# A change to a kernel

A Trainium2 kernel in Tile for eight cores. Each change is traced through the code before it is run; then its result is given, and at the end why.

## The inputs

From the reference program:

~~~python
D_MODEL = 1024
BATCH = 1
SEQ = 1024
DEPTH = 1
D_HEAD = 64
A_WIDTH = D_MODEL // 4
B_HEADS = (D_MODEL // 2) // D_HEAD
B_WIDTH = B_HEADS * D_HEAD
C_WIDTH = D_MODEL // 4
D_MIX = A_WIDTH + B_WIDTH + C_WIDTH
SPLIT_SIZES = (A_WIDTH, A_WIDTH, A_WIDTH,
               B_WIDTH, B_WIDTH, B_WIDTH,
               C_WIDTH, C_WIDTH)
IN_COLS = sum(SPLIT_SIZES)
DILATED_BRANCHES = ((128, 1), (512, 4), (2048, 16))
BLK = 128
NUM_BUCKETS = 32
MAX_DISTANCE = 2048
SHORT_CONV = 3
CONFORMER_CONV = 31
FFN_CONV = 3
D_FF = ((8 * D_MODEL // 3 + 127) // 128) * 128
EPS = 1e-6
NEG = -1e30
kernel_name = 'hybrid_shortconv_dilatedattn_conformer_trunk'
_drawn_inputs = setup_float32
def setup_float32(seed: int = 0) -> dict:
    key = jax.random.key(0)
    ks = jax.random.split(key, 20)
    f32 = jnp.float32
    def nrm(k, shape, scale):
        return jax.random.normal(k, shape, f32) * scale
    return {
        'x': nrm(ks[0], (BATCH, SEQ, D_MODEL), 1.0),
        'norm_mix_g': 1.0 + nrm(ks[1], (DEPTH, D_MODEL), 0.02),
        'w_in': nrm(ks[2], (DEPTH, D_MODEL, IN_COLS), D_MODEL ** -0.5),
        'conv_a_w': nrm(ks[3], (DEPTH, SHORT_CONV, A_WIDTH), SHORT_CONV ** -0.5),
        'conv_c_w': nrm(ks[4], (DEPTH, CONFORMER_CONV, C_WIDTH), CONFORMER_CONV ** -0.5),
        'conv_c_b': nrm(ks[5], (DEPTH, C_WIDTH), 0.02),
        'ln_c_g': 1.0 + nrm(ks[6], (DEPTH, C_WIDTH), 0.02),
        'ln_c_b': nrm(ks[7], (DEPTH, C_WIDTH), 0.02),
        'out_norm_g': 1.0 + nrm(ks[8], (DEPTH, D_MIX), 0.02),
        'w_out': nrm(ks[9], (DEPTH, D_MIX, D_MODEL), D_MIX ** -0.5),
        'norm_ffn_g': 1.0 + nrm(ks[10], (DEPTH, D_MODEL), 0.02),
        'w_up': nrm(ks[11], (DEPTH, D_MODEL, 2 * D_FF), D_MODEL ** -0.5),
        'conv_f_w': nrm(ks[12], (DEPTH, FFN_CONV, 2 * D_FF), FFN_CONV ** -0.5),
        'w_down': nrm(ks[13], (DEPTH, D_FF, D_MODEL), D_FF ** -0.5),
        'rel_bias': nrm(ks[14], (NUM_BUCKETS, B_HEADS), 0.5),
        'final_g': 1.0 + nrm(ks[15], (D_MODEL,), 0.02),
    }
def setup_float32(seed=0):
    import zlib
    import numpy as np
    out = dict(_drawn_inputs(seed))
    spreads = {}
    factors = {'conv_c_b': 3.675,
     'ln_c_g': 5.919,
     'ln_c_b': 7.292,
     'out_norm_g': 3.947,
     'norm_ffn_g': 5.157,
     'final_g': 2.867}
    for name, (base, spread) in spreads.items():
        noise = np.random.default_rng([zlib.crc32(name.encode()), seed]).standard_normal(out[name].shape)
        drawn = base * np.exp(spread * noise) if base else spread * noise
        out[name] = __import__('jax').numpy.asarray(drawn.astype(out[name].dtype))
    for name, factor in factors.items():
        out[name] = (out[name] * factor).astype(out[name].dtype)
    return out
def setup_inputs():
    return {k: jnp.asarray(v).astype(jnp.bfloat16) for k, v in setup_float32(0).items()}
~~~

## The kernel

This version passes the check below. Parts that the changes do not touch are left out, as marked.

~~~python
import math
import ml_dtypes
import numpy as np
import concourse.bass as bass
import concourse.tile as tile
from concourse import mybir
from concourse.libnrt import PhysicalAddress, get_dma_mask_from_physical, logical_to_physical_core_id
BF = mybir.dt.bfloat16
F32 = mybir.dt.float32
AF = mybir.ActivationFunctionType
ALU = mybir.AluOpType
AX = mybir.AxisListType
NEG = -1e30
EPS = 1e-6
S = 1024
D = 1024
DFF = 2816
L1, L3 = 383, 255
def input_shard_spec():
    return {}
def _bucket(dist):
    d = np.maximum(dist, 1).astype(np.float32)
    large = 16 + (np.log(d / np.float32(16)) / np.float32(math.log(128.0)) * np.float32(16)).astype(np.int32)
    large = np.minimum(large, 31)
    return np.where(dist < 16, dist, large)
def _onehots():
    cols = []
    for dil in (1, 4):
        m = np.arange(L1)
        for rel in (255 - m, m - 127):
            cols.append((rel, (rel >= 0) & (rel <= 128), dil))
    m = np.arange(L1)
    m3 = np.arange(L3)
    for rel in (127 - m3, m3 - 127):
        cols.append((rel, (rel >= 0) & (rel % 2 == 0), 8))
    out = []
    for rel, ok, dil in cols:
        b = _bucket(np.maximum(rel, 0) * dil)
        a = np.zeros((33, rel.size), np.float32)
        for c in range(rel.size):
            if ok[c]:
                a[b[c], c] = 1.0
            else:
                a[32, c] = NEG
        out.append(a)
    return out
def _consts():
    ident = np.eye(128, dtype=np.float32)
    p = np.arange(128)
    i32 = (p[:, None] % 32 == np.arange(32)[None]).astype(np.float32)
    i16 = (p[:, None] % 16 == np.arange(16)[None]).astype(np.float32)
    m2 = (p[:, None] // 32 == np.arange(4)[None]).astype(np.float32)
    m3 = (p[:, None] // 16 == np.arange(8)[None]).astype(np.float32)
    return np.concatenate(
        [ident, -ident[::-1], i32, i16, m2, m3], axis=1
    ).astype(ml_dtypes.bfloat16)
def kernel(tc, ins, outs):
# ... lines 58 to 64 left out
    oh = _onehots()[::2]
    oh.append(np.zeros((33, -sum(a.shape[1] for a in oh) % 128), np.float32))
    ohw = sum(a.shape[1] for a in oh)
    oh_t = nc.inline_tensor(np.concatenate(oh, axis=1).astype(ml_dtypes.bfloat16), name="c_oh")
    cst_t = nc.inline_tensor(_consts(), name="c_cst")
    hm = np.ones((8, 128), np.float32)
    hm[0] = 0
    hm_t = nc.inline_tensor(hm, name="c_hm")
    scr = nc.dram_tensor("c_scr", [1, ohw], BF)
    I32 = mybir.dt.int32
    scv = nc.dram_tensor("c_scv", [S, 64], BF)
    pid = nc.sync.partition_id()
    from contextlib import ExitStack
    with ExitStack() as st:
        pool = st.enter_context(tc.sbuf_pool(name="main", bufs=1))
        psum = st.enter_context(tc.psum_pool(name="ps", bufs=6))
        psacc = st.enter_context(tc.psum_pool(name="psacc", bufs=1))
        early_cm = ExitStack()
        early = early_cm.enter_context(tc.sbuf_pool(name="early", bufs=1))
        def PS(shape, dt=F32, name="ps"):
            return psum.tile(shape, dt, name=name, tag="ps")
        MS = mybir.EngineType
        ms1 = ExitStack()
        ms1.enter_context(tc.manual_schedule(engines={MS.PE, MS.Activation, MS.DVE, MS.Pool, MS.SP}))
        rb = pool.tile([33, 1], BF, name="rb")
        nc.vector.memset(rb[32:33, :], 1.0)
        xts = []
        xT = early.tile([128, 8, 32 + S], BF, name="xT")
        vec = early.tile([70, 128], BF, name="vec")
        vecb = early.tile([28, 128], BF, name="vecb")
        cfl = pool.tile([44, 3, 128], BF, name="cf")
        VO = {}
        rows = [0, 0]
        def vrow(eng, which, nm, src, n):
            t = (vec, vecb)[which]
            r = rows[which]
            eng.dma_start(out=t[r : r + n, :], in_=src)
            VO[nm] = (which, r)
            rows[which] += n
        wqkv = early.tile([128, 8, 192], BF, name="wqkv")
        oht = early.tile([33, ohw], BF, name="oht")
        idn = pool.tile([128, 316], BF, name="idn")
        A23 = early.tile([128, 1552], BF, name="A23")
# ... lines 108 to 112 left out
        def load_x(i):
            xt = early.tile([128, D], BF, name="xt", tag="xt", bufs=8)
            nc.sync.dma_start(out=xt[:], in_=x[128 * i : 128 * i + 128, :])
            xts.append(xt)
        load_x(0)
        nc.sync.dma_start(out=idn[:], in_=cst_t[:, :])
# ... lines 119 to 125 left out
        def load_wqkv(j):
            nc.sync.dma_start(
                out=wqkv[:, :, 64 * j : 64 * j + 64],
                in_=w_in[:, :, bass.ds(pid * 64 + 768 + 512 * j, 64)],
            )
# ... lines 131 to 135 left out
        hmask = pool.tile([128, 1], F32, name="hmask")
        nc.sync.dma_start(out=hmask[:], in_=hm_t[bass.ds(pid, 1), :].rearrange("a p -> p a"))
        Rr = early.tile([128, 32 + S], F32, name="Rr")
        ones = pool.tile([128, 4, 128], BF, name="ones")
# ... lines 140 to 143 left out
        one1 = pool.tile([128, 1], F32, name="one1")
# ... lines 145 to 148 left out
        oT = [psacc.tile([128, 512], F32, name=f"oT{i}") for i in range(2)]
        def warm(n):
            wt = PS([128, 512], name="warm")
            for _ in range(n):
                nc.tensor.matmul(wt[:], lhsT=ones[:, 3, :], rhs=ones[:].rearrange("p a b -> p (a b)"), start=True, stop=True, skip_group_check=True)
        w_c = early.tile([128, 8, 512], BF, name="w_c")
        w_a = early.tile([128, 8, 768], BF, name="w_a")
        dg = early.tile([128, 62, 128], BF, name="dg")
        P1 = early.tile([128, 8, 256], BF, name="P1")
        P2a = early.tile([128, 4, 256], BF, name="P2a")
        P2b = early.tile([128, 4, 128], BF, name="P2b")
        P3 = early.tile([128, 8, 128], BF, name="P3")
        PT = [early.tile([128, 8, 128], BF, name=f"PT{i}") for i in range(5)]
        qa = early.tile([65, S], BF, name="qa")
        ka = early.tile([65, S], BF, name="ka")
        Vb = []
        for b in range(3):
            vb = early.tile([128, 8, 128], BF, name=f"V{b}")
# ... lines 167 to 170 left out
        onec = pool.tile([128, 3], BF, name="onec")
# ... lines 172 to 174 left out
        gate = pool.tile([64, 2], BF, name="gate")
        ysend = pool.tile([64, 8, 130], BF, name="ysend")
        yrecv = pool.tile([128, 8, 130], BF, name="yrecv")
        nc.vector.memset(ysend[:, 0, 0:2], 0.0)
        mhalf = pool.tile([128, 4], F32, name="mhalf")
        nc.gpsimd.memset(mhalf[:], -0.5)
        cmat = pool.tile([128, 2, 128], BF, name="cmat")
        nc.gpsimd.memset(cmat[:, 1, :], -1.0 / 256)
        warm(4)
        gfin = pool.tile([128, D], BF, name="gfin")
        wup01 = pool.tile([128, 2, 8, 2, 256], BF, name="wup01", tag="gather")
        wup = []
        def load_wup(t, c):
            for hf in range(2):
                o = hf * DFF + 256 * c
                nc.sync.dma_start(out=t[:, :, hf, :], in_=w_up[:, :, o : o + 256])
            wup.append(t)
        vecT = [pool.tile([128, 70], F32, name="vecT"), pool.tile([128, 28], F32, name="vecTb")]
        def vtrans(which):
            n = rows[which]
            vps = PS([128, n], BF, name="vps")
            nc.tensor.transpose(vps[:], (vec, vecb)[which][0:n, :], ident[0:n, 0:n])
            nc.vector.tensor_copy(vecT[which][:, 0:n], vps[:])
        def V(nm, i=0):
            w, r = VO[nm]
            return vecT[w][:, r + i : r + i + 1]
        ss = pool.tile([128, 8], F32, name="ss")
        rs = pool.tile([128, 8], F32, name="rs")
        rsb = pool.tile([128, 2, 8], BF, name="rsb")
        junk = early.tile([128, D], BF, name="junk")
        junkv = early.tile([128, D], BF, name="junkv")
        id32 = early.tile([128, 128], BF, name="id32")
        def vsq(i):
            nc.vector.scalar_tensor_tensor(
                junkv[:], xts[i][:], 1.0, xts[i][:], op0=ALU.mult, op1=ALU.mult, accum_out=ss[:, i : i + 1]
            )
        def xtile(i):
            tp = PS([128, 8, 128], BF, name="tp")
            for k in range(8):
                nc.tensor.transpose(tp[:, k, :], xts[i][:, 128 * k : 128 * k + 128], ident)
            if i == 1:
                vsq(1)
            else:
                nc.scalar.activation(junk[:], xts[i][:], AF.Square, accum_out=ss[:, i : i + 1])
            nc.vector.tensor_copy(xT[:, :, 32 + 128 * i : 160 + 128 * i], tp[:])
        def rstd(n):
            g = slice(4 * n, 4 * n + 4)
            nc.gpsimd.tensor_scalar(rs[:, g], ss[:, g], D * EPS, None, op0=ALU.add)
            nc.gpsimd.tensor_tensor(rs[:, g], rs[:, g], mhalf[:], op=ALU.pow)
            nc.gpsimd.tensor_copy(rsb[:, 0, g], rs[:, g])
            nc.gpsimd.tensor_tensor(rsb[:, 1, g], rs[:, g], rsb[:, 0, g], op=ALU.subtract)
        def rows_of_rstd(n):
            rp = PS([128, 4, 128], name="rrp")
            for j in range(4):
                for w in range(2):
                    nc.tensor.matmul(
                        rp[:, j, :],
                        lhsT=rsb[:, w, 4 * n + j : 4 * n + j + 1].to_broadcast([128, 128]),
                        rhs=id32[:],
                        start=(w == 0),
                        stop=(w == 1),
                    )
            return Rr[:, 32 + 512 * n : 544 + 512 * n], rp[:].rearrange("p j q -> p (j q)")
        zps = {}
        def zqk(n, lo=0, hi=8):
            xs = slice(32 + 512 * n, 544 + 512 * n)
            if lo == 0:
                zps[n] = PS([128, 512], name="zqk")
            for k in range(lo, hi):
                nc.tensor.matmul(zps[n][:], lhsT=wqkv[:, k, 0:128], rhs=xT[:, k, xs], start=(k == 0), stop=(k == 7))
        def zv(i):
            for k in range(8):
                nc.tensor.matmul(
                    zvp[i // 4][:, i % 4, :], lhsT=xT[:, k, 32 + 128 * i : 160 + 128 * i], rhs=wqkv[:, k, 128:192], start=(k == 0), stop=(k == 7)
                )
        def evac(n):
            sl = slice(512 * n, 512 * n + 512)
            xs = slice(32 + 512 * n, 544 + 512 * n)
            nc.vector.scalar_tensor_tensor(qa[0:64, sl], zps[n][0:64, :], -0.125, Rr[0:64, xs], op0=ALU.mult, op1=ALU.mult)
            nc.vector.tensor_tensor(ka[0:64, sl], zps[n][64:128, :], Rr[64:128, xs], op=ALU.mult)
        xtile(0)
        xtile(1)
        vtrans(0)
        nc.vector.tensor_scalar(cmat[:, 0, :], ident, -1.0 / 256, None, op0=ALU.add)
        nc.vector.tensor_scalar(id32[:], ident, 32.0, None, op0=ALU.mult)
        xtile(2)
        offs = np.cumsum([0] + [a.shape[1] for a in oh])
        nb = ohw // 128
        bp = PS([128, nb], name="bp")
        for b in range(nb):
            nc.tensor.matmul(bp[:, b : b + 1], lhsT=oht[:, 128 * b : 128 * b + 128], rhs=rb[:], start=True, stop=True)
        bvt = early.tile([128, nb], BF, name="bvt")
        nc.vector.tensor_copy(bvt[:], bp[:])
        warm(2)
        xtile(3)
        A2T = early.tile([128, 4, 128], BF, name="A2T")
        A3T = early.tile([128, 8, 128], BF, name="A3T")
        def perm(t, n):
            nc.scalar.copy(
                t[:].rearrange("p r (g s) -> p r g s", g=n),
                ident.rearrange("p (s r) -> p r s", r=n).unsqueeze(2).to_broadcast([128, n, n, 128 // n]),
            )
        perm(A3T, 8)
        dga = 0
        cch = pool.tile([128, 62], F32, name="cch")
        nc.vector.tensor_scalar(cch[:], vecT[0][:, VO["cc"][1] : VO["cc"][1] + 62], 0.5, None, op0=ALU.mult)
        def dgs(n, eng=nc.gpsimd):
            nonlocal dga
            for i in range(dga, dga + n):
                h, j = i // 31, i % 31
                w = cch[:, 2 * j + h : 2 * j + h + 1]
                if eng is nc.scalar:
                    eng.mul(dg[:, 2 * j + h, :], ident, w)
                else:
                    eng.tensor_scalar(dg[:, 2 * j + h, :], ident, V("cc", 2 * j + h), 0.5, op0=ALU.mult, op1=ALU.mult)
            dga += n
        dgs(6)
        rstd(0)
        dgs(6)
        bq = PS([nb, 128], BF, name="bq")
        nc.tensor.transpose(bq[:], bvt[:], ident)
        warm(2)
        bvec = early.tile([nb, 128], BF, name="bvec")
        nc.vector.tensor_copy(bvec[:], bq[:])
        T12 = early.tile([128, 2, 256], BF, name="T12")
        T3 = early.tile([128, 128], BF, name="T3")
# ... lines 301 to 310 left out
        woa = early.tile([128, 2, D], BF, name="woa")
        wob = early.tile([128, 4, D], BF, name="wob")
        woc = early.tile([128, 2, D], BF, name="woc")
# ... lines 314 to 333 left out
        rs32 = pool.tile([128, 8], F32, name="rs32")
# ... lines 335 to 345 left out
        for lo, n, w, src in ((0, 4, 4, i32), (512, 8, 8, i16)):
# ... lines 347 to 350 left out
        zvp = [PS([128, 4, 64], name="zv") for _ in range(2)]
        def vevac(lo, hi):
            nc.vector.tensor_tensor(
                Vb[0][:, lo:hi, 0:64], zvp[lo // 4][:], rs32[:, lo:hi].unsqueeze(2).to_broadcast([128, hi - lo, 64]), op=ALU.mult
            )
# ... lines 356 to 361 left out
        hTo = early.tile([128, 8, 160], BF, name="hTo")
        xTo = pool.tile([128, 8, 130], BF, name="xTo")
        for k in range(8):
            nc.scalar.activation(hTo[:, k, :], xT[:, k, bass.ds(pact, 160)], AF.Copy, scale=V("g_mix", k))
        ro = pool.tile([128, 160], BF, name="ro")
# ... lines 367 to 369 left out
        u = pool.tile([128, 2, 160], BF, name="u")
        def cproj(h, j):
            cp = oT[h][:, 0:320].rearrange("p (j t) -> p j t", j=2)
            for k in range(8):
                c = 256 * j + 128 * h
                nc.tensor.matmul(cp[:, j, :], lhsT=w_c[:, k, c : c + 128], rhs=hTo[:, k, :], start=(k == 0), stop=(k == 7))
        ths = [pool.tile([128, 160], F32, name=f"sig{h}") for h in range(2)]
        def csig(h):
            nc.scalar.activation(ths[h][:], oT[h][:, 160:320], AF.Tanh, scale=0.5)
        def cglu(h):
            nc.vector.scalar_tensor_tensor(u[:, h, :], ths[h][:], 1.0, oT[h][:, 0:160], op0=ALU.add, op1=ALU.mult)
        ah = pool.tile([128, 2, 132], BF, name="ah")
        aps = {}
        def aproj(h, js):
            if js[0] == 0:
                aps[h] = PS([128, 3, 132], name="ap")
            ap = aps[h]
            for j in js:
                c = 256 * j + 128 * h
                for k in range(8):
                    nc.tensor.matmul(ap[:, j, :], lhsT=w_a[:, k, c : c + 128], rhs=hTo[:, k, 28:160], start=(k == 0), stop=(k == 7))
# ... lines 391 to 395 left out
        nm = pool.tile([128, 24], F32, name="nm")
        sm = pool.tile([128, 24], F32, name="sm")
        m2 = nm[:, 8:16].rearrange("p (n r) -> p n r", n=2)
        def score(dst, q, k, bias):
            nc.tensor.matmul(dst, lhsT=q, rhs=k, start=True, stop=False)
            nc.tensor.matmul(dst, lhsT=nflip, rhs=bias, start=False, stop=True)
        def rmin(dst, src):
            nc.vector.tensor_reduce(dst, src, axis=AX.X, op=ALU.min)
        def ex(dst, src, c):
            nc.scalar.activation(dst, src, AF.Exp, bias=nm[:, c : c + 1], scale=-1.0, accum_out=sm[:, c : c + 1])
        def qb(n):
            return q64[:, 128 * n : 128 * n + 128]
        def g1(n):
            sp = PS([128, 2, 256], name="sp")
            for j in range(2):
                score(sp[:, j, :], qb(n + j), k64[:, 128 * (n + j - 1) : 128 * (n + j + 1)], T1)
            rmin(nm[:, n : n + 2], sp[:])
            return sp
        def g1e():
            sp = PS([128, 512], name="sp")
            score(sp[:, 0:256], qb(7), k64[:, 768:1024], T1)
            score(sp[:, 256:384], qb(0), k64[:, 0:128], T1[:, 128:256])
            rmin(nm[:, 7:8], sp[:, 0:256])
            rmin(nm[:, 0:1], sp[:, 256:384])
            return sp
        def g2(rr):
            sp = PS([128, 2, 256], name="sp")
            for j in range(2):
                r = 2 * rr + j
                score(sp[:, j, :], q4[:, r, 128:256], k4[:, r, :], T2)
            rmin(m2[:, 1, 2 * rr : 2 * rr + 2], sp[:])
            for j in range(2):
                r = 2 * rr + j
                ex(P2a[:, r, :], sp[:, j, :], 12 + r)
        def g2e():
            sp = PS([128, 4, 128], name="sp")
            for r in range(4):
                score(sp[:, r, :], q4[:, r, 0:128], k4[:, r, 0:128], T2[:, 128:256])
            rmin(m2[:, 0, :], sp[:])
            for r in range(4):
                ex(P2b[:, r, :], sp[:, r, :], 8 + r)
        def g3(h):
            sp = PS([128, 4, 128], name="sp")
            for j in range(4):
                i = 4 * h + j
                score(sp[:, j, :], q8[:, i, :], k8[:, i, :], T3)
            rmin(nm[:, 16 + 4 * h : 20 + 4 * h], sp[:])
            for j in range(4):
                i = 4 * h + j
                ex(P3[:, i, :], sp[:, j, :], 16 + i)
        uc = pool.tile([128, 2, 130], BF, name="uc")
        cps = []
        def conv(h, lo, hi):
            if lo == 0:
                cps.append(PS([128, 130], name="cvp"))
            for j in range(lo, hi):
                nc.tensor.matmul(cps[h][:], lhsT=dg[:, 2 * j + h, :], rhs=u[:, h, j : j + 130], start=(j == 0), stop=(j == 30))
            if hi == 31:
                nc.vector.tensor_scalar(uc[:, h, :], cps[h][:], V("cb", h), None, op0=ALU.add)
        g2(0)
        g2(1)
        for i in range(4, 8):
            zv(i)
        vevac(4, 8)
        nc.sync.dma_start(out=w_a[:, 0:4, :], in_=w_in[:, 0:4, 0:768])
        nc.sync.dma_start(out=scv[:, :].rearrange("(i p) c -> p i c", p=128), in_=Vb[0][:, :, 0:64])
        nc.sync.dma_start(out=woc[:], in_=w_out[768:1024, :].rearrange("(k p) n -> p k n", p=128))
        nc.sync.dma_start(
            out=Vb[1][:, :, 0:64].rearrange("p (r n) c -> p r n c", r=4),
            in_=bass.AP(scv, 0, [[4 * 64, 128], [64, 4], [512 * 64, 2], [1, 64]]),
        )
        nc.sync.dma_start(out=Vb[2][:, :, 0:64], in_=scv[:, :].rearrange("(p i) c -> p i c", i=8))
        nc.sync.dma_start(out=w_a[:, 4:8, :], in_=w_in[:, 4:8, 0:768])
        nc.sync.dma_start(out=cfl[:], in_=ins["conv_f_w"][0].rearrange("j (m p) -> m j p", p=128))
        for c in range(2):
            load_wup(wup01[:, c], c)
        g2e()
        mpb = PS([128, 128], name="mp")
        mp, bs = mpb[:, 0:16], mpb[:, 16:112]
        X2 = pool.tile([128, 4, 2, 4], BF, name="X2")
        nc.vector.tensor_tensor(
            X2[:],
            m2.rearrange("p n r -> p r n").unsqueeze(3).to_broadcast([128, 4, 2, 4]),
            mk2.unsqueeze(1).unsqueeze(1).to_broadcast([128, 4, 2, 4]),
            op=ALU.mult,
        )
        vtrans(1)
        g3(0)
        g3(1)
        X3 = pool.tile([128, 8, 8], BF, name="X3")
        nc.vector.tensor_tensor(
            X3[:],
            nm[:, 16:24].unsqueeze(2).to_broadcast([128, 8, 8]),
            mk3.unsqueeze(1).to_broadcast([128, 8, 8]),
            op=ALU.mult,
        )
        def wobg(eng, h):
            if eng is nc.scalar:
                eng.mul(wob[:, h, :], wob[:, h, :], V("go", 2 + h))
            else:
                eng.tensor_scalar(wob[:, h, :], wob[:, h, :], V("go", 2 + h), 1.0, op0=ALU.mult, op1=ALU.mult)
        s1s = [g1(1), g1(3)]
        for r in range(4):
            nc.tensor.matmul(mp[:, 0:8], lhsT=A2[:, r, :], rhs=X2[:, r, :, :], start=(r == 0), stop=(r == 3))
        for i in range(8):
            nc.tensor.matmul(mp[:, 8:16], lhsT=A3[:, i, :], rhs=X3[:, i, :], start=(i == 0), stop=(i == 7))
        mj = pool.tile([128, 8], BF, name="mj")
        m01 = pool.tile([128, 8], F32, name="m01")
        nc.vector.tensor_copy(m01[:], mp[:, 0:8])
        nc.vector.tensor_tensor(m01[:], mp[:, 8:16], m01[:], op=ALU.min)
        s1s.append(g1(5))
        s1s.append(g1e())
        cproj(0, 1)
        cproj(0, 0)
        cproj(1, 1)
        csig(0)
        nc.vector.tensor_tensor(mj[:], m01[:], nm[:, 0:8], op=ALU.min)
        nc.vector.tensor_copy(nm[:, 0:8], mj[:])
        cglu(0)
        def ex1(lo, hi):
            for n in range(lo, hi):
                ex(P1[:, n, :], s1s[(n - 1) // 2][:, (n - 1) % 2, :], n)
        ex(P1[:, 0, 128:256], s1s[3][:, 256:384], 0)
        ex1(1, 3)
        for r in range(4):
            nc.tensor.matmul(bs[:, 8 * r : 8 * r + 8], lhsT=A2T[:, r, :], rhs=mj[:], start=True, stop=True)
        for i in range(8):
            nc.tensor.matmul(bs[:, 32 + 8 * i : 40 + 8 * i], lhsT=A3T[:, i, :], rhs=mj[:], start=True, stop=True)
        cproj(1, 0)
        wt = pool.tile([128, 24], F32, name="wt")
        bx = pool.tile([128, 96], F32, name="bx")
        nc.vector.tensor_tensor(
            bx[:, 0:32].rearrange("p (t g) -> p t g", g=4),
            bs[:, 0:32].rearrange("p (t g) -> p t g", g=4),
            mk2.unsqueeze(1).to_broadcast([128, 8, 4]),
            op=ALU.mult,
        )
# ... lines 533 to 548 left out
        first = [True, True]
        def pv(bank, dst, v, p, last=False):
            nc.tensor.matmul(dst, lhsT=v, rhs=p, start=first[bank], stop=last, skip_group_check=True)
            first[bank] = False
        o4 = [t[:].rearrange("p (s r) -> p r s", r=4) for t in oT]
        o8 = [t[:].rearrange("p (s r) -> p r s", r=8) for t in oT]
        def wscale(t, c):
            nc.vector.tensor_scalar(t, t, wt[:, c : c + 1], None, op0=ALU.mult)
        def tr(g, blocks, eng):
            tp = PS([128, 8, 128], BF, name="ptp")
            for i, b in enumerate(blocks):
                nc.tensor.transpose(tp[:, i, :], b, ident)
            n = len(blocks)
            (nc.vector.tensor_copy if eng else nc.scalar.copy)(PT[g][:, 0:n, :], tp[:, 0:n, :])
        b1 = [(n, j) for n in range(8) for j in range(2) if n + j]
        def pv1(g, bl):
            for i, (n, j) in enumerate(bl):
                pv(n // 4, oT[n // 4][:, 128 * (n % 4) : 128 * (n % 4) + 128], Vb[0][:, n - 1 + j, :], PT[g][:, i, :])
# ... lines 567 to 573 left out
        sw = pool.tile([128, 16], F32, name="sw")
        nc.vector.tensor_tensor(sw[:], sm[:, 8:24], wt[:, 8:24], op=ALU.mult)
        Y2 = pool.tile([128, 4, 2, 4], BF, name="Y2")
# ... lines 577 to 582 left out
        Y3 = pool.tile([128, 8, 8], BF, name="Y3")
# ... lines 584 to 596 left out
        den = pool.tile([128, 8], F32, name="den")
        rdb = pool.tile([128, 8], BF, name="rden")
# ... lines 599 to 604 left out
        rrow = early.tile([64, 2, 512], BF, name="rrow")
        def rsp(bk):
            rps = PS([64, 4, 128], name="rps")
            for j in range(4):
                n = 4 * bk + j
                nc.tensor.matmul(rps[:, j, :], lhsT=rdb[:, n : n + 1].to_broadcast([128, 64]), rhs=ident, start=True, stop=True)
            nc.scalar.copy(rrow[:, bk, :], rps[:].rearrange("p j t -> p (j t)"))
# ... lines 612 to 619 left out
        def pv3(bk):
            for i in range(8):
                pv(bk, o8[bk][:, i, :], Vb[2][:, i, :], PT[4][:, i, 64 * bk : 64 * bk + 64], last=(i == 7))
        def ysnd(bk):
            nc.vector.tensor_tensor(
                ysend[:, 4 * bk : 4 * bk + 4, 2:130],
                oT[bk][0:64, :].rearrange("p (s t) -> p s t", s=4),
                rrow[:, bk, :].rearrange("p (s t) -> p s t", s=4),
                op=ALU.mult,
            )
# ... lines 630 to 638 left out
        goch = pool.tile([128, 2], F32, name="goch")
        lbh = pool.tile([128, 2], F32, name="lbh")
# ... lines 641 to 648 left out
        dga3 = early.tile([128, 6, 128], BF, name="dga3")
# ... lines 650 to 653 left out
        mid = pool.tile([2, 2], BF, name="mid")
        nc.vector.tensor_scalar(mid[:], ident[0:2, 0:2], hmask[0:2, :], None, op0=ALU.mult)
        ya = pool.tile([128, 2, 130], BF, name="ya")
        yaf = pool.tile([128, 2, 130], F32, name="yaf")
        ag = [pool.tile([128, 2, 132], F32, name=f"ag{h}") for h in range(2)]
        def yag(h):
            nc.scalar.copy(ag[h][:], aps[h][:, 0:2, :])
        def yah(h):
            nc.vector.tensor_tensor(ah[:, h, :], aps[h][:, 2, :], ag[h][:, 0, :], op=ALU.mult)
        def taps(h):
            for j in range(3):
                nc.tensor.matmul(aps[h][:, 0, 0:130], lhsT=dga3[:, 2 * j + h, :], rhs=ah[:, h, j : j + 130], start=(j == 0), stop=(j == 2))
        def yaf_(h):
            nc.vector.tensor_tensor(yaf[:, h, :], aps[h][:, 0, 0:130], ag[h][:, 1, 2:132], op=ALU.mult)
        def row_rstd(nm, sq, n, col, po, halo=None):
# ... lines 669 to 673 left out
            r_ = pool.tile([128, 2], BF, name=nm + "r")
            sb_ = pool.tile([128, 2], F32, name=nm + "b")
# ... lines 676 to 681 left out
        def cpath():
# ... lines 683 to 686 left out
            sq2 = pool.tile([128, 2, 130], BF, name="sq2")
            nc.scalar.activation(sq2[:], cen[:], AF.Square)
            dc = pool.tile([128, 2, 130], F32, name="dc")
# ... lines 690 to 697 left out
            du = pool.tile([128, 2, 130], F32, name="du")
            nc.vector.tensor_tensor(du[:], dc[:], rc.unsqueeze(1).to_broadcast([128, 2, 130]), op=ALU.mult)
            ec = pool.tile([128, 2, 130], F32, name="ec")
            dl = pool.tile([128, 2, 130], F32, name="dl")
# ... lines 702 to 705 left out
            yield
            nc.vector.scalar_tensor_tensor(du[:], ec[:], 1.0, dl[:], op0=ALU.add, op1=ALU.mult)
            sqc = pool.tile([128, 2, 130], BF, name="sqc")
            nc.scalar.activation(sqc[:], du[:], AF.Square)
            yield
            r = row_rstd("rd", lambda h, sl: sqc[:, h, sl], 2, 2, misc[1][:, 0:256])
# ... lines 712 to 718 left out
        yc = pool.tile([128, 2, 130], BF, name="yc")
# ... lines 720 to 725 left out
        misc = [psacc.tile([128, 512], F32, name=f"oT{i}") for i in range(2)]
        def mslices(m0):
            nm = min(3, 8 - m0)
            return nm, slice(m0, m0 + nm), [slice(128 * m, 128 * m + 128) for m in range(m0, m0 + nm)]
        x2T = [pool.tile([128, min(3, 8 - m0), 130], BF, name=f"x2T{m0}") for m0 in (0, 3, 6)]
        sqf = [pool.tile([128, min(3, 8 - m0), 130], BF, name=f"sqf{m0}") for m0 in (0, 3, 6)]
        xg = [pool.tile([128, 130], BF, name=f"xg{k}") for k in range(8)]
        sqb = pool.tile([128, 4, 130], BF, name="sqb")
        sq3 = pool.tile([128, 2, 130], BF, name="sq3")
        cfT = pool.tile([128, 3, 44], F32, name="cfT")
        def outb(g):
            nm, mt, mc = mslices(3 * g)
            for j in range(nm):
                for h in range(4):
                    nc.tensor.matmul(ops[g][:, j, :], lhsT=wob[:, h, mc[j]], rhs=yrecv[:, 2 * h, :], start=(j == 0 and h == 0), stop=False, skip_group_check=True)
        rbg = row_rstd("rb", lambda h, sl: sqb[:, h, sl], 4, 1, misc[0][:, 0:256])
        ra = row_rstd("ra", lambda h, sl: sq3[:, h, sl], 2, 0, misc[0][:, 256:512])
        def outc(g):
            nm, mt, mc = mslices(3 * g)
            for j in range(nm):
                for h in range(2):
                    nc.tensor.matmul(ops[g][:, j, :], lhsT=woc[:, h, mc[j]], rhs=yc[:, h, :], start=False, stop=False, skip_group_check=True)
        aproj(0, [0])
        nc.vector.tensor_copy(yrecv[64:128, 0:8:2, :], yrecv[0:64, 1:8:2, :])
        next(cgen)
        nc.scalar.activation(sqb[:], yrecv[:, 0:8:2, :], AF.Square)
        aproj(0, [1])
        next(cgen)
        aproj(0, [2])
        yag(0)
        yah(0)
        next(rbg)
        next(rbg)
        aproj(1, [0])
        next(cgen)
        aproj(1, [1])
        rb_ = next(rbg)
        nc.vector.tensor_tensor(yrecv[:, 0:8:2, :], yrecv[:, 0:8:2, :], rb_.unsqueeze(1).to_broadcast([128, 4, 130]), op=ALU.mult)
        aproj(1, [2])
        yag(1)
        ops = [PS([128, min(3, 8 - m0), 130], name="op") for m0 in (0, 3, 6)]
        taps(0)
        next(cgen)
        yah(1)
        yaf_(0)
        outb(0)
        taps(1)
        yaf_(1)
        next(cgen)
        nc.scalar.activation(sq3[:], yaf[:], AF.Square)
        outb(1)
        next(ra)
        next(ra)
        next(cgen)
        outb(2)
        cfps = PS([128, 3, 64], BF, name="cfps")
        for j in range(3):
            nc.tensor.transpose(cfps[:, j, 0:44], cfl[:, j, :], ident[0:44, 0:44])
# ... lines 784 to 788 left out
        def outa(g):
            nm, mt, mc = mslices(3 * g)
            for j in range(nm):
                for h in range(2):
                    nc.tensor.matmul(ops[g][:, j, :], lhsT=woa[:, h, mc[j]], rhs=ya[:, h, :], start=False, stop=(h == 1), skip_group_check=True)
            nc.vector.tensor_tensor(x2T[g][:], ops[g][:], xTo[:, mt, :], op=ALU.add)
        def xgs(eng, k):
            if eng is nc.scalar:
                eng.mul(xg[k][:], x2T[k // 3][:, k % 3, :], V("gf", k))
            else:
                eng.tensor_scalar(xg[k][:], x2T[k // 3][:, k % 3, :], V("gf", k), None, op0=ALU.mult)
        def sqs(eng, g):
            eng.tensor_tensor(sqf[g][:], x2T[g][:], x2T[g][:], op=ALU.mult)
        outa(0)
        xgs(nc.scalar, 0)
        xgs(nc.scalar, 1)
        xgs(nc.vector, 2)
        sqs(nc.gpsimd, 0)
        outc(2)
        outa(1)
# ... lines 809 to 814 left out
        for g in (1, 2):
            sqs(nc.vector, g)
        early_cm.close()
        late = st.enter_context(tc.sbuf_pool(name="late", bufs=1, reuse_waits="tile"))
        wdn = []
        def load_wdn(c):
            t = late.tile([128, 2, D], BF, name=f"wdn{c}")
            nc.sync.dma_start(out=t[:], in_=w_down[:, 2 * c : 2 * c + 2, :])
            wdn.append(t)
        wup2 = pool.tile([128, 8, 2, 256], BF, name="wup2")
        nc.sync.dma_start(out=wup2[:, :, 0, :], in_=w_up[:, :, 512:768])
        nc.sync.dma_start(out=gate[:], in_=ysend[:, 4, 2:4])
        nc.sync.dma_start(out=wup2[:, :, 1, :], in_=w_up[:, :, DFF + 512 : DFF + 768])
        wup.append(wup2)
        for c in range(3, 11):
            t = late.tile([128, 8, 2, 256], BF, name=f"wup{c}")
# ... lines 831 to 833 left out
        for c in range(7, 11):
            load_wdn(c)
        nc.sync.dma_start(out=gfin[:], in_=ins["final_g"][:].unsqueeze(0).to_broadcast([128, D]))
        rfs = pool.tile([128, 130], F32, name="rfs_sb")
        gT = late.tile([128, 22, 128], BF, name="gT")
        wk = st.enter_context(tc.sbuf_pool(name="wk", bufs=4))
        def upmm(m, src, ups=None, ks=range(8)):
            up = PS([128, 2, 130], name="up") if ups is None else ups
            for j in range(2):
                for k in ks:
                    nc.tensor.matmul(
                        up[:, j, :],
                        lhsT=wup[m // 2][:, k, j, 128 * (m % 2) : 128 * (m % 2) + 128],
                        rhs=src(k),
                        start=(k == 0 and j == 0),
                        stop=(k == 7),
                        skip_group_check=True,
                    )
            return up
        NE = 5
        xgk = lambda k: xg[k][:]
        early_up = [upmm(m, xgk, None, [0]) for m in range(3)]
        for k in (1, 2):
            for m in range(3):
                upmm(m, xgk, early_up[m], [k])
        upmm(0, xgk, early_up[0], range(3, 6))
        rfg = row_rstd("rf", lambda h, sl: sqf[h // 3][:, h % 3, sl], 8, 2, misc[0][:, 0:256], halo=mid[:])
        next(rfg)
        next(rfg)
        for m in range(1, 3):
            upmm(m, xgk, early_up[m], range(3, 6))
        for m in range(2):
            upmm(m, xgk, early_up[m], range(6, 8))
        rf = next(rfg)
        nc.scalar.copy(rfs[:], rf)
        nc.scalar.activation(onec[:, 0:1], ones[:, 3, 0:1], AF.Silu)
        upmm(2, xgk, early_up[2], range(6, 8))
        early_up += [upmm(m, xgk) for m in range(3, NE)]
        h2 = [pool.tile([128, 130], BF, name=f"h2T{k}") for k in range(8)]
        for k in range(8):
            nc.vector.tensor_tensor(h2[k][:], xg[k][:], rf, op=ALU.mult)
        h2k = lambda k: h2[k][:]
        dn = [psacc.tile([128, 512], F32, name=f"oT{i}") for i in range(2)]
        def down(m, hs=(0, 1)):
            for h in hs:
                nc.tensor.matmul(
                    dn[h][:],
                    lhsT=gT[:, m, :],
                    rhs=wdn[m // 2][:, m % 2, 512 * h : 512 * h + 512],
                    start=False,
                    stop=(m == 21),
                    skip_group_check=True,
                )
        def glu(m, a, b):
            sg = wk.tile([128, 128], F32, name="sg", tag="sg")
            nc.scalar.activation(sg[:], a[:], AF.Silu)
            nc.gpsimd.tensor_tensor(gT[:, m, :], sg[:], b[:], op=ALU.mult)
        LAG = 7
        upn = []
        for m in range(22):
            if m < NE:
                for e in range(2 if m == 0 else m + 1, min(m + 2, NE)) if m else range(2):
                    un = wk.tile([128, 2, 130], F32, name="upn", tag="upn", bufs=3)
                    nc.vector.tensor_tensor(un[:], early_up[e][:], rfs[:].unsqueeze(1).to_broadcast([128, 2, 130]), op=ALU.mult)
                    upn.append(un)
                up = upn[m]
            else:
                up = upmm(m, h2k)
            if m == NE:
                for h in range(2):
                    for k in range(4):
                        nc.tensor.matmul(
                            dn[h][:, 128 * k : 128 * k + 128],
                            lhsT=x2T[(4 * h + k) // 3][:, (4 * h + k) % 3, 2:130],
                            rhs=ident,
                            start=(k == 0),
                            stop=False,
                            skip_group_check=True,
                        )
            cv = []
            for j in range(2):
                t = wk.tile([128, 128], F32, name=f"t{j}", tag=f"t{j}")
                nc.scalar.activation(t[:], up[:, j, 2:130], AF.Copy, scale=cfT[:, 2, 22 * j + m : 22 * j + m + 1])
                cv.append(t)
            for q in (1, 0):
                for j, t in enumerate(cv):
                    ci = 22 * j + m
                    nc.vector.scalar_tensor_tensor(
                        t[:], up[:, j, q : q + 128], cfT[:, q, ci : ci + 1], t[:], op0=ALU.mult, op1=ALU.add
                    )
            if m:
                glu(m - 1, *prev)
            prev = cv
            if m >= LAG:
                down(m - LAG)
        glu(21, *prev)
        nc.scalar.activation(onec[:, 1:2], ones[:, 3, 0:1], AF.Sqrt)
        for m in range(22 - LAG, 19):
            down(m)
        for h in range(2):
            for m in (19, 20, 21):
                down(m, (h,))
        ms1.close()
        fs = pool.tile([128, 4], F32, name="fs")
        jk = late.tile([128, 512], BF, name="jk")
        for h in range(2):
            nc.scalar.activation(jk[:], dn[h][:], AF.Square, accum_out=fs[:, h : h + 1])
            if h == 0:
                nc.gpsimd.tensor_scalar(fs[:, 2:3], fs[:, 0:1], 1.0 / D, EPS, op0=ALU.mult, op1=ALU.add)
        nc.scalar.activation(fs[:, 3:4], fs[:, 1:2], AF.Sqrt, scale=1.0 / D, bias=fs[:, 2:3])
        nc.vector.reciprocal(fs[:, 3:4], fs[:, 3:4])
        NP = 4
        W = D // NP
        hs = [slice(W * h, W * h + W) for h in range(NP)]
        obs = []
        for h in range(NP):
            ob = late.tile([128, W], BF, name=f"ob{h}")
            o = (W * h) % 512
            nc.vector.scalar_tensor_tensor(ob[:], dn[W * h // 512][:, o : o + W], fs[:, 3:4], gfin[:, hs[h]], op0=ALU.mult, op1=ALU.mult)
            obs.append(ob)
        oall = pool.tile([128, 8, D], BF, name="oall", tag="gather")
        with tc.collective(replica_groups=groups, shared_outs=[oall[:]], sems=NP) as cc:
            for arm in tc.SwitchCoreId([mybir.EngineType.Pool], n=128):
                rank = arm.logical % 8
                phys = [logical_to_physical_core_id(arm.logical - rank + r, arm.node_id_4, trn_type="TRN2") for r in range(8)]
                if rank:
                    to = PhysicalAddress.from_phys(phys[0], node_id=arm.node_id_4)
                    for h in range(NP):
                        cc.remote_dma(
                            oall[:, rank, hs[h]],
                            obs[h][:],
                            remote_sem=cc.sems[h],
                            pid=to.pnc,
                            routing_id=to.rid,
                            dma_engine_mask=get_dma_mask_from_physical(phys[rank], phys[0]),
                        )
                else:
                    cc.wait_entry_barrier(synchronizes=[oall[:]])
                    n = sum(bin(get_dma_mask_from_physical(phys[r], phys[0])).count("1") for r in range(1, 8))
                    for h in range(NP):
                        cc.wait_inc(cc.sems[h], n, acquire=[oall[:, :, hs[h]]])
        with tc.If(pid == 0):
            for h in range(NP):
                nc.sync.dma_start(out=out[0, 0:128, hs[h]], in_=obs[h][:])
            for h in range(NP):
                nc.sync.dma_start(
                    out=out[0, 128:1024, hs[h]].rearrange("(r p) f -> p r f", p=128), in_=oall[:, 1:8, hs[h]]
                )
~~~

## The check

Each version is built for the chip and then run in the instruction-level simulator with its race detector on. The run must end, and the outputs must be finite and agree with the reference within bounds. A version can fail by a data race, a semaphore race, a deadlock, NaN or inf, wrong values, a read of memory that it has not written, or a refusal by the build. The simulator fills memory that was never written with NaN and refuses most reads of bytes that still belong to an earlier tile. Tile gives a tile its slot at its first write; tiles of one tag take their slots in the order in which the code first writes them, while other ready work may be reordered; a deadlock over slots is found when the kernel is built.

## Change 1, to the kernel above

~~~diff
--- before.py
+++ after.py
@@ -77,12 +77,16 @@
     from contextlib import ExitStack
     with ExitStack() as st:
         pool = st.enter_context(tc.sbuf_pool(name="main", bufs=1))
-        psum = st.enter_context(tc.psum_pool(name="ps", bufs=6))
+        psum = st.enter_context(tc.psum_pool(name="ps", bufs=5))
         psacc = st.enter_context(tc.psum_pool(name="psacc", bufs=1))
         early_cm = ExitStack()
         early = early_cm.enter_context(tc.sbuf_pool(name="early", bufs=1))
+        psn = [0, False]
         def PS(shape, dt=F32, name="ps"):
-            return psum.tile(shape, dt, name=name, tag="ps")
+            psn[0] += 1
+            if psn[0] % 6 or psn[1]:
+                return psum.tile(shape, dt, name=name, tag="ps")
+            return psum.tile(shape, dt, name=name, tag="px", bufs=1)
         MS = mybir.EngineType
         ms1 = ExitStack()
         ms1.enter_context(tc.manual_schedule(engines={MS.PE, MS.Activation, MS.DVE, MS.Pool, MS.SP}))
@@ -850,6 +854,7 @@
                         skip_group_check=True,
                     )
             return up
+        psn[1] = True
         NE = 5
         xgk = lambda k: xg[k][:]
         early_up = [upmm(m, xgk, None, [0]) for m in range(3)]
@@ -870,16 +875,24 @@
         upmm(2, xgk, early_up[2], range(6, 8))
         early_up += [upmm(m, xgk) for m in range(3, NE)]
         h2 = [pool.tile([128, 130], BF, name=f"h2T{k}") for k in range(8)]
+        upn = []
+        def scale_up(e):
+            un = wk.tile([128, 2, 130], F32, name="upn", tag="upn", bufs=3)
+            nc.vector.tensor_tensor(un[:], early_up[e][:], rfs[:].unsqueeze(1).to_broadcast([128, 2, 130]), op=ALU.mult)
+            upn.append(un)
+        scale_up(0)
         for k in range(8):
             nc.vector.tensor_tensor(h2[k][:], xg[k][:], rf, op=ALU.mult)
         h2k = lambda k: h2[k][:]
-        dn = [psacc.tile([128, 512], F32, name=f"oT{i}") for i in range(2)]
-        def down(m, hs=(0, 1)):
+        dn = [psacc.tile([128, 512], F32, name=f"oT{i}") for i in range(2)] + [psum.tile([128, 512], F32, name="dn2", tag="px", bufs=1)]
+        dcol = [(0, 512), (512, 768), (768, 1024)]
+        def down(m, hs=(0, 1, 2)):
             for h in hs:
+                lo, hi = dcol[h]
                 nc.tensor.matmul(
-                    dn[h][:],
+                    dn[h][:, 0 : hi - lo],
                     lhsT=gT[:, m, :],
-                    rhs=wdn[m // 2][:, m % 2, 512 * h : 512 * h + 512],
+                    rhs=wdn[m // 2][:, m % 2, lo:hi],
                     start=False,
                     stop=(m == 21),
                     skip_group_check=True,
@@ -889,24 +902,21 @@
             nc.scalar.activation(sg[:], a[:], AF.Silu)
             nc.gpsimd.tensor_tensor(gT[:, m, :], sg[:], b[:], op=ALU.mult)
         LAG = 7
-        upn = []
         for m in range(22):
             if m < NE:
-                for e in range(2 if m == 0 else m + 1, min(m + 2, NE)) if m else range(2):
-                    un = wk.tile([128, 2, 130], F32, name="upn", tag="upn", bufs=3)
-                    nc.vector.tensor_tensor(un[:], early_up[e][:], rfs[:].unsqueeze(1).to_broadcast([128, 2, 130]), op=ALU.mult)
-                    upn.append(un)
+                for e in range(m + 1, min(m + 2, NE)):
+                    scale_up(e)
                 up = upn[m]
             else:
                 up = upmm(m, h2k)
             if m == NE:
-                for h in range(2):
-                    for k in range(4):
+                for h, (lo, hi) in enumerate(dcol):
+                    for k in range(lo // 128, hi // 128):
                         nc.tensor.matmul(
-                            dn[h][:, 128 * k : 128 * k + 128],
-                            lhsT=x2T[(4 * h + k) // 3][:, (4 * h + k) % 3, 2:130],
+                            dn[h][:, 128 * k - lo : 128 * k - lo + 128],
+                            lhsT=x2T[k // 3][:, k % 3, 2:130],
                             rhs=ident,
-                            start=(k == 0),
+                            start=(128 * k == lo),
                             stop=False,
                             skip_group_check=True,
                         )
@@ -930,27 +940,32 @@
         nc.scalar.activation(onec[:, 1:2], ones[:, 3, 0:1], AF.Sqrt)
         for m in range(22 - LAG, 19):
             down(m)
-        for h in range(2):
+        for h in range(3):
             for m in (19, 20, 21):
                 down(m, (h,))
-        ms1.close()
-        fs = pool.tile([128, 4], F32, name="fs")
+        fs = pool.tile([128, 8], F32, name="fs")
         jk = late.tile([128, 512], BF, name="jk")
-        for h in range(2):
-            nc.scalar.activation(jk[:], dn[h][:], AF.Square, accum_out=fs[:, h : h + 1])
+        dgn = late.tile([128, 768], F32, name="dgn")
+        for h, (lo, hi) in enumerate(dcol):
+            nc.scalar.activation(jk[:, 0 : hi - lo], dn[h][:, 0 : hi - lo], AF.Square, accum_out=fs[:, h : h + 1])
             if h == 0:
-                nc.gpsimd.tensor_scalar(fs[:, 2:3], fs[:, 0:1], 1.0 / D, EPS, op0=ALU.mult, op1=ALU.add)
-        nc.scalar.activation(fs[:, 3:4], fs[:, 1:2], AF.Sqrt, scale=1.0 / D, bias=fs[:, 2:3])
-        nc.vector.reciprocal(fs[:, 3:4], fs[:, 3:4])
+                nc.gpsimd.tensor_scalar(fs[:, 3:4], fs[:, 0:1], 1.0 / D, EPS, op0=ALU.mult, op1=ALU.add)
+            elif h == 1:
+                nc.gpsimd.tensor_scalar(fs[:, 4:5], fs[:, 1:2], 1.0 / D, fs[:, 3:4], op0=ALU.mult, op1=ALU.add)
+            if h < 2:
+                nc.vector.tensor_tensor(dgn[:, lo:hi], dn[h][:, 0 : hi - lo], gfin[:, lo:hi], op=ALU.mult)
+        nc.scalar.activation(fs[:, 5:6], fs[:, 2:3], AF.Sqrt, scale=1.0 / D, bias=fs[:, 4:5])
+        nc.vector.reciprocal(fs[:, 6:7], fs[:, 5:6])
         NP = 4
         W = D // NP
         hs = [slice(W * h, W * h + W) for h in range(NP)]
-        obs = []
-        for h in range(NP):
-            ob = late.tile([128, W], BF, name=f"ob{h}")
-            o = (W * h) % 512
-            nc.vector.scalar_tensor_tensor(ob[:], dn[W * h // 512][:, o : o + W], fs[:, 3:4], gfin[:, hs[h]], op0=ALU.mult, op1=ALU.mult)
-            obs.append(ob)
+        obs = [late.tile([128, W], BF, name=f"ob{h}") for h in range(NP)]
+        rn = fs[:, 6:7]
+        nc.vector.tensor_scalar(obs[0][:], dgn[:, hs[0]], rn, None, op0=ALU.mult)
+        nc.scalar.mul(obs[1][:], dgn[:, hs[1]], rn)
+        nc.vector.tensor_scalar(obs[2][:], dgn[:, hs[2]], rn, None, op0=ALU.mult)
+        nc.vector.scalar_tensor_tensor(obs[3][:], dn[2][:, 0:256], rn, gfin[:, hs[3]], op0=ALU.mult, op1=ALU.mult)
+        ms1.close()
         oall = pool.tile([128, 8, D], BF, name="oall", tag="gather")
         with tc.collective(replica_groups=groups, shared_outs=[oall[:]], sems=NP) as cc:
             for arm in tc.SwitchCoreId([mybir.EngineType.Pool], n=128):
~~~

### Trace

1. Hunks, in order.
 - PSUM pool `ps`: `bufs=6` becomes 5. `PS` counts its calls; each call whose number is a multiple of 6 uses tag `px`, `bufs=1`, until `psn[1]` is set.
 - `psn[1] = True` is set before `early_up`, so later `PS` tiles use tag `ps` only.
 - `scale_up(0)` moves ahead of the `h2` products. `dn` gains a third tile, tag `px`. `down` splits the columns 512/256/256 by `dcol`.
 - The main loop scales one early tile per trip, and the residual injection follows `dcol`.
 - Tail: `ms1.close()` moves later, `fs` grows to 8 columns, `dgn` [128,768] F32 is new, the sum of squares has three parts, and the `obs` products go to DVE and ACT.

2. PSUM size: 5 `ps` + 1 `px` + 2 `psacc` = 8 banks of 2 KiB per partition. The Trainium skill's PSUM page gives 8 banks. The largest tiles are [128,512] F32 and [128,8,128] BF, each 2048 bytes. The space fits.

3. Third accumulator. `dcol = [(0, 512), (512, 768), (768, 1024)]`. At m = 5: h=0 takes k=0..3 at columns 0..511, with start at k=0. h=1 takes k=4,5 at columns 0 and 128, with start at k=4 (512 == lo). h=2 takes k=6,7 at columns 0 and 128, with start at k=6 (768 == lo). The PSUM page says a start clears the whole bank's bits in the written quadrants and that a clear bit means overwrite, so k=5 and k=7 land as plain writes. Each tile has its own bank, so no group clears another. `down` then adds with `start=False` over `dn[h][:, 0 : hi - lo]` and `wdn[...][:, m % 2, lo:hi]`, whose widths are equal. `x2T[k // 3][:, k % 3, 2:130]` gives (0,0) for k=0 and (2,1) for k=7; `x2T[2]` has two rows. Correct.

4. Early tiles with five slots. `early_up` has NE=5 tiles, all `ps`. Does tile 6 (`upmm(5)`) wait on something behind it? Tile 0 is released by `scale_up(0)`, which needs only `rfs` (ACT copy of `rf`) and matmuls issued before. Trips m=0..3 scale e=1..4; m=4 has `range(5, 5)`, empty. All five are scaled once, and `upn[m]` exists before use. With `upn` at 3 buffers, e=3 at m=2 needs `upn[0]` free, whose readers are in trip 0. Closed, since trip 0 precedes trip 2 in the manual order.

5. Tail values. Pool computes fs3 = fs0/D + EPS, then fs4 = fs1/D + fs3. ACT takes sqrt(fs2/D + fs4) into fs5, and DVE the reciprocal into fs6. That is the RMS over 1024 columns, EPS once. Pool touches only SBUF. `dgn` columns 0:512 and 512:768 are written before `obs[0..2]` read 0:256, 256:512 and 512:768; `obs[3]` reads `dn[2][:, 0:256]` with `gfin[:, 768:1024]`. One PSUM tensor input per DVE instruction, as the PSUM page requires. ACT and DVE share banks of `dn[0]` and `dn[1]`, and Tile orders same-bank accesses of two engines. Under the manual order ACT runs Square x3, Sqrt, mul; Pool runs two adds; DVE runs two products, reciprocal, three products. No edge points backward. `dgn` adds 3 KiB and goes into space that `early` gave up; the printed `early` tiles sum well above the printed `late` plus `wk` tiles.

6. Late `px` reuse. `aps` (2), `ops` (3) and `cfps` are six consecutive calls, if no unprinted call falls between. Any six consecutive numbers hold exactly one multiple of 6, so five sit in `ps` and one in `px`. `dn[2]` takes `px` at m=5, by which time the last earlier `px` tile has had its readers on ACT or DVE. No cycle there.

7. The middle of the kernel: `px` holds one tile, so two `px` tiles six calls apart must not be alive together. With one tag of six slots that constraint did not exist in this form. Which tile lives longest? `mpb = PS([128, 128], name="mp")` is created before `vtrans(1)`, written by the `mp[:, 0:8]` matmuls after `s1s = [g1(1), g1(3)]`, and last read at `bx`. Calls following it: `vps` c+1, `g3(0)` c+2, `g3(1)` c+3, `g1(1)` c+4, `g1(3)` c+5, `g1(5)` c+6, `g1e` c+7. So `mpb` and `g1(5)` are exactly six apart: both are `px` if c is a multiple of 6.

8. What would happen then? PE writes `mp`, so `mpb` takes the `px` slot. `g1(5)` must write `sp`, which waits for release of `mpb`. `mpb` is also `bs`, written by `rhs=mj[:]` matmuls and read by `bx`. `mj` needs `nm[:, 0:8]`, which includes columns 5 and 6 from `rmin(nm[:, n : n + 2], sp[:])` inside `g1(5)`. The cycle is closed: `g1(5)` waits for `mpb`, `mpb` waits for `mj`, `mj` waits for `g1(5)`. PE order in the manual schedule makes it certain too, since the `bs` matmuls come after `g1(5)`.

9. The value of c. Printed calls: `warm(4)` 1, `xtile(0)` 2, `xtile(1)` 3, `vtrans(0)` 4, `xtile(2)` 5, `bp` 6 (`px`), `warm(2)` 7, `xtile(3)` 8, `bq` 9, `warm(2)` 10. Lines 301 to 350 are partly left out, but some of their calls are forced: `xT` has eight blocks and only four are transposed in print, so `xtile(4..7)` adds 4 (14); `evac` needs `zps[0]` and `zps[1]`, so `zqk` adds 2 (16); `Rr` has two halves, each from `rows_of_rstd`, adding 2 (18). Then `zvp` 19 and 20, `g2(0)` 21, `g2(1)` 22, `g2e` 23, `mpb` 24.

10. 24 % 6 is 0, so by this count `mpb` is `px`, and `g1(5)` is call 30, also `px`. An unprinted extra `warm` would shift c and remove this particular collision; no printed line shows one, and lines 314 to 333 cannot be checked.

11. The other residues. The five tiles alive together are c, c+4, c+5, c+6 and c+7. For c not a multiple of 6, at most one is `px` and at most five are `ps`, which fits, since the `g3` tiles are freed by `ex` without `mj`. So only residue 0 locks here. `conv` tiles in unprinted lines may also live across several `tr` calls; that stays open.

12. Weighing. The arithmetic of the tail and the three accumulators hold. The one fault found is the slot cycle between `mpb` and `g1(5)`, certain at c = 24, which the printed and forced calls give. The residual doubt is an unseen `PS` call. The forecast is that the slot wait can never be met and the build reports a deadlock.

Verdict before the run: it deadlocks (chance of passing: 40 in 100).

### Result

The version deadlocked.

~~~text
concourse.bass_interp.DeadlockException: Deadlock detected!
Tile sp_653 (needed by I-654, InstMatmult from kernel.py::404) is waiting for a slot of tag 'px' of pool 'ps' (bufs=1); all of that tag's slots are held by mp_589.
If the tiles on a line above must be live at the same time, raise bufs= for their tag or give some of them another tag.
Core 0, ins I-655, InstMatmult from kernel.py::405 deadlocked waiting for instruction I-654, InstMatmult from kernel.py::404 to start in instruction I-655
Core 0, ins I-656, InstMatmult from kernel.py::404 deadlocked waiting for instruction I-655, InstMatmult from kernel.py::405 to start in instruction I-656
Core 0, ins I-657, InstMatmult from kernel.py::405 deadlocked waiting for instruction I-655, InstMatmult from kernel.py::405 to start in instruction I-657
Core 0, ins I-657, InstMatmult from kernel.py::405 deadlocked waiting for instruction I-656, InstMatmult from kernel.py::404 to start in instruction I-657
Core 0, ins I-658, InstTensorReduce from kernel.py::407 deadlocked waiting for instruction I-655, InstMatmult from kernel.py::405 to complete in instruction I-658
Core 0, ins I-658, InstTensorReduce from kernel.py::407 deadlocked waiting for instruction I-657, InstMatmult from kernel.py::405 to complete in instruction I-658
Core 0, ins I-660, InstMatmult from kernel.py::404 deadlocked waiting for instruction I-657, InstMatmult from kernel.py::405 to start in instruction I-660
Core 0, ins I-663, InstMatmult from kernel.py::405 deadlocked waiting for instruction I-661, InstMatmult from concourse/ke
~~~

## Trying a fix

Steps 7 to 10 of the trace found this fault: mp_589 is `mpb`, call 24, and sp_653 is the tile of `g1(5)`, call 30, both under `px` with bufs=1. A repair must give `px` only to tiles emptied where they are filled, as `xtile` and `tr` do.

~~~diff
--- before.py
+++ after.py
@@ -82,10 +82,8 @@
         early_cm = ExitStack()
         early = early_cm.enter_context(tc.sbuf_pool(name="early", bufs=1))
-        psn = [0, False]
         def PS(shape, dt=F32, name="ps"):
-            psn[0] += 1
-            if psn[0] % 6 or psn[1]:
-                return psum.tile(shape, dt, name=name, tag="ps")
-            return psum.tile(shape, dt, name=name, tag="px", bufs=1)
+            if name in ("tp", "ptp"):
+                return psum.tile(shape, dt, name=name, tag="px", bufs=1)
+            return psum.tile(shape, dt, name=name, tag="ps")
         MS = mybir.EngineType
         ms1 = ExitStack()
@@ -855,5 +853,4 @@
                     )
             return up
-        psn[1] = True
         NE = 5
         xgk = lambda k: xg[k][:]
~~~

Every `tp` or `ptp` tile is copied out before the next is requested, so `px` cannot close a cycle, and `dn[2]` follows them all. The four `g1` and `g1e` tiles plus `mpb` make exactly five in `ps`; `aps` and `ops` also make five. The PSUM total stays at eight banks. The main risk is a left-out stretch that holds six other tiles at once, and next to it an unseen fault in the tail. Chance of passing: 75 in 100.

The patched version passed the check.

The pass confirms the cure: no `px` tile's release waits on a later one; it was not run on a chip. The patch gives up the rotation over calls and the overlap of a transpose group with the copy of the one before. "must give `px` only to tiles emptied where they are filled" is too strong: `dn[2]` keeps `px` across the trips. "call 24" and "call 30" rest on inferred calls in left-out lines.

## Why change 1 failed

The deciding rule is in the message: a tile waits while all slots of its tag are held. A tag with one slot therefore needs every holder to be released without any result of a later one. Before the change `mpb` and every `sp` shared six slots, so `g1(5)` could take one freed by `vps` or a `g3` tile.

On a chip. The build stops while the instructions are being ordered, so no program exists and nothing reaches a chip.

The trace in hindsight. Steps 7 and 8 decided it: the offset of six from `mpb` to `g1(5)` recounts correctly, and `nm` columns 5 and 6 close the loop through `mj`. Step 7's last read at `bx` is the last printed one. Step 9's total of 24 rests on left-out lines (four `xtile`, two `zqk` and two `rows_of_rstd` calls, inferred from use); the message confirms only that `mpb` had tag `px`, hence a call number divisible by six. That settles step 10's doubt for this collision. Step 11's doubt about `conv` tiles across `tr` calls on the counted slot stays open: the patched version keeps `cvp` off `px`. Its pass shows that five `ps` slots are enough once the transpose tiles use `px`, and bears out the three accumulators and the tail of steps 3 and 5 as far as the check compares them.

To carry over. When a change splits one tag's slots by a running call count, find tiles that live across other calls and check whether one that is one or more full periods later lands on the same single slot while its result is needed, directly or through other tiles, to release the first.
